# A change to a kernel

A Trainium2 kernel in raw Bass. Each change is traced through the code before it is run; then its result is given, and at the end why.

## The inputs

From the reference program:

~~~python
D_MODEL = 1024
BATCH = 1
SEQ = 256
DEPTH = 1
GRID_W = 64
CTX_LEN = 256
N_Q_HEADS = 8
N_KV_HEADS = 2
HEAD_DIM = 64
GROUP = N_Q_HEADS // N_KV_HEADS
ATTN_DIM = N_Q_HEADS * HEAD_DIM
KV_DIM = N_KV_HEADS * HEAD_DIM
CONV_DIM = D_MODEL - ATTN_DIM
MIX_DIM = ATTN_DIM + CONV_DIM
CONV_K = 3
OFF_K = ATTN_DIM
OFF_V = OFF_K + KV_DIM
OFF_B = OFF_V + KV_DIM
OFF_C = OFF_B + CONV_DIM
OFF_U = OFF_C + CONV_DIM
MIX_IN_DIM = OFF_U + CONV_DIM
D_FF = 2816
N_MOD = 9
ROPE_THETA = 10000.0
Q_BLOCK = 128
ATTN_SCALE = HEAD_DIM ** -0.5
EPS = 1e-6
A_GROUPS = 4
A_GROUP_DIM = 128
A_WIDTH = A_GROUPS * A_GROUP_DIM
CHUNK = 128
N_HEADS = 4
HEAD_DIM_2 = 128
B_WIDTH = N_HEADS * HEAD_DIM_2
KV_LATENT = 256
ROT_DIM = HEAD_DIM_2 // 4
IDX_HEADS = 4
IDX_DIM = 64
IDX_ROT = IDX_DIM // 4
TOPK_MAX = 256
ROPE_THETA_2 = 500000.0
N_BRANCHES = 2
PEER_HEADS = 8
PEER_KEY_DIM = 256
PEER_HALF = PEER_KEY_DIM // 2
N_KEYS = 128
N_EXPERTS = N_KEYS * N_KEYS
PEER_TOPK = 16
PEER_BLOCK = 128
def setup_inputs(seed=0):
    out = dict(first_inputs(seed))
    for name, value in second_inputs(seed + 1).items():
        if name != "x":
            out[name + "_2"] = value
    return out
def setup_inputs(seed=0):
    import zlib
    import numpy as np
    out = dict(_drawn_inputs(seed))
    spreads = {}
    factors = {'norm_ffn1': 3.909,
     'q_norm': 5.591,
     'k_norm': 5.942,
     'attn_out_norm': 3.184,
     'conv_out_norm': 3.26,
     'norm_ffn2': 3.898,
     'norm1_g_2': 2.845,
     'v_norm_g_2': 26.821,
     'v_norm_b_2': 25.757,
     'kv_norm_g_2': 8.0,
     'q_norm_g_2': 8.0,
     'k_norm_g_2': 8.0,
     'norm2_g_2': 37.784,
     'spatial_b_2': 3.754}
    for name, (base, spread) in spreads.items():
        noise = np.random.default_rng([zlib.crc32(name.encode()), seed]).standard_normal(out[name].shape)
        drawn = base * np.exp(spread * noise) if base else spread * noise
        out[name] = __import__('jax').numpy.asarray(drawn.astype(out[name].dtype))
    for name, factor in factors.items():
        out[name] = (out[name] * factor).astype(out[name].dtype)
    return out
~~~

## The kernel

This version passes the check below. Parts that the changes do not touch are left out, as marked.

~~~python
from contextlib import ExitStack
import numpy as np
import concourse.bass as bass
from concourse import mybir
F32 = mybir.dt.float32
U32 = mybir.dt.uint32
I32 = mybir.dt.int32
FR = mybir.dt.float32r
ALU = mybir.AluOpType
ACT = mybir.ActivationFunctionType
AX = mybir.AxisListType.X
EPS = 1e-6
BIG = 1e30
NS = 8
# ... lines 15 to 26 left out
for _n, _w in [("ident", 128), ("pick", 2), ("ones", 128), ("perm2", 128), ("perm3", 128), ("both", 128), ("perm4", 128),
# ... lines 28 to 36 left out
class Tally:
    def __init__(self, sem, step=1):
        self.sem, self.step, self.n, self.value, self.counted = sem, step, 0, {}, False
    def to(self, *name):
        self.n += 1
        self.value[name] = self.n * self.step
        return self.sem, self.step
    def also(self, *name):
        self.value[name] = self.n * self.step
    def at(self, *name):
        return self.sem, self.value[name] if self.counted else self.value.get(name, self.step)
    def now(self):
        return self.sem, self.n * self.step
class Once:
    def __init__(self, e):
        self.e, self.met = e, {}
    def wait_ge(self, sem, value):
        if self.met.get(sem.name, 0) < value:
            self.met[sem.name] = value
            self.e.wait_ge(sem, value)
# ... lines 57 to 66 left out
        self.turn, self.held, self.use, self.i = list(range(6)), set(), {}, 0
# ... lines 68 to 75 left out
        before, self.use[b], self.of[key] = self.use.get(b), key, b
# ... lines 77 to 105 left out
def mix_order():
    out = [("proj", "q", c) for c in range(4)] + [("copy", "q"), ("proj", "kv", 0), ("rope", "q", 0), ("rope", "q", 1)]
    out += [("proj", "kv", 1), ("copy", "k"), ("turn", "q", 0), ("turn", "q", 1), ("sums",), ("rope", "k"), ("proj", "gc", 0),
# ... lines 109 to 114 left out
    for n in range(20):
        if n < 16 and n % 2 == 0:
            out += [("front", n), ("front", n + 1)]
        if 2 <= n < 18:
            out.append(("back", n - 2))
        if n >= 4:
            out.append(("pv", n - 4))
        if due:
            out.append(due.pop(0))
        if fillers:
            out.append(fillers.pop(0))
# ... lines 126 to 167 left out
    work += [("proj", "u", j) for j in range(4)] + [("proj", "g", j) for j in range(16)]
    work += [("proj", "wa", j) for j in range(4)]
    out = [("proj", "qi", 0), ("proj", "qi", 1), ("proj", "ki", 0), ("proj", "ck", 0), ("proj", "ck", 1)]
    for n, s in enumerate(work):
        out += ahead.get(n, []) + [s] + behind.get(n, [])
    return out
MIX = mix_order()
SEC = second_order()
# ... lines 176 to 190 stand in the diff
    for hd, c in ((1, 0), (2, 5), (3, 13), (4, 22), (5, 28), (6, 34), (7, 40)):
        at.update({c + p: ("route", 0, hd, p) for p in range(5)})
    at.update({45 + p: ("route", 1, 0, p) for p in range(5)})
    at.update({50 + p: ("route", 1, 1, p) for p in range(5)})
    for hd in range(2, 8):
        at.update({8 * (hd + 5) + p: ("route", 1, hd, p) for p in range(5)})
    return at
def peer_order(early, later):
# ... lines 199 to 201 left out
    out += [("wo", 0, 0, 1), ("wo out", 0, 0), ("wo out", 0, 1)]
    for d in range(2, 8):
        out += [("wo", 0, d), ("wo out", 0, d)]
    out += [("first",), ("query out", 0, 0, 128), ("sub", 0), ("query out", 1, 0, 128), ("sub", 1), ("norm", 0),
            ("turn_h", 0, 0), ("turn_h", 0, 1), ("route", 0, 0, 2), ("norm out", 0), ("turn_h out", 0, 0), ("turn_h out", 0, 1),
# ... lines 207 to 209 left out
    for j in (2, 3):
        out += [("query", j, 0, 128), ("query out", j, 0, 128)]
# ... lines 212 to 214 left out
    for c in range(128):
        t, k0 = divmod(2 * c, 128)
        out += [("gather", t, k0), ("dot", t, k0)]
        out += extra.get(c, [])
        if c in routes:
            out.append(routes[c])
        if c in (40, 41, 100, 101):
            out.append(("turn_y", c // 64, c % 2))
        out.append(("second", t, k0))
        for s in extra.get(c, []):
            done[s[:2] if s[0] == "query" else s] = c
            out.append((s[0] + " out",) + s[1:])
        if c in routes and routes[c][3] in (0, 3):
            out.append(("exp" if routes[c][3] else "sub out",) + routes[c][1:3])
        if c == 67:
            out.append(("finish", 0))
    out.append(("finish", 1))
    free = [(-1, n) for n in range(early)] + [(max(done[x] for x in keys) + 1, early + i) for i, keys in enumerate(later)]
    buf, use = {}, {}
    for g in range(256):
        t, k = divmod(g, 128)
        at, n = min(free)
        free.remove((at, n))
        if g:
            free.append((g // 2 + 1, n))
        times, before = use.get(n, (0, None))
        buf[t, k] = n, times + 1, before
        use[n] = times + 1, (t, k)
    return out, buf
def program(nc, T, out, dbg=None):
    ctx = ExitStack()
    with ctx:
        def sb(name, shape, dt=F32):
            return ctx.enter_context(nc.sbuf_tensor(name, shape, dt))
        def sem(name):
            return ctx.enter_context(nc.semaphore(name))
        mm, ac, dv, po = (Tally(sem(n)) for n in ("pe_group", "act_result", "dve_result", "pool_result"))
        s_hi, s_lo = sem("high_part"), sem("low_part")
        s_w = [sem(f"weights_in{i}") for i in range(NS)]
# ... lines 254 to 260 stand in the diff
        psum = [ctx.enter_context(nc.psum_tensor(f"ps{i}", [128, 512], F32)) for i in range(8)]
        ring = sb("ring", [128, NS, 1024])
        with ExitStack() as once:
            WR, HR, AR = (once.enter_context(nc.sbuf_tensor(n, [128, w], FR))
                          for n, w in (("WR", 8192), ("HR", 8192), ("AR", 11264)))
        WF, HF, AA = (sb(n, [128, w]) for n, w in (("WF", 8192), ("HF", 8192), ("AF", 11264)))
# ... lines 267 to 272 stand in the diff
        sqf = work[:, 1536:2560]
        Rf = work[:, 2560:3584]
        sg = work[:, 3584:4608].rearrange("p (i t) -> p i t", i=2)
        cv = sb("cv", [128, CVN])
        kc = sb("kc", [128, KCN])
        M = sb("M", [128, 72, 2])
        Mr = sb("Mr", [128, 72, 2])
        co = sb("co", [128, 8, 2])
        m2h = sb("m2h", [128, 8, 2])
        small = sb("small", [128, 64])
        bnb = sb("bnb", [128, 12])
# ... lines 284 to 319 left out
        hs = sb("hs", [128, 128])
# ... lines 321 to 354 left out
        rq = hs[:, 0:8]
# ... lines 356 to 362 left out
        yb_f = AB[:, 0:2048].rearrange("p (h n t) -> p h n t", h=4, n=2)[:, :, 1, :]
        mg = AA[:, 0:2048].rearrange("p (t k c) -> p t k c", t=2, k=8)
        st = small[:, 32:48]
        S2 = 128 ** -0.5
        skw = XT[:, :, 256:512].rearrange("p k (a n) -> p k a n", a=2)
        hN = AA[:, 0:2048].rearrange("p (t d) -> p t d", t=2)
        hF = AA[:, 4096:6144].rearrange("p (k t) -> p k t", k=8)
        rt_ = small[:, 32:34]
# ... lines 371 to 376 stand in the diff
        def pieces(region, *shapes):
            at, res = 0, []
            for shape, dt in shapes:
                n = int(np.prod(shape))
                a = region[:, at:at + n]
                at += n
                assert at <= region.shape[1]
                if dt is not F32:
                    a = a.bitcast(dt)
                res.append(a.rearrange("p (a b) -> p a b", a=shape[0]) if len(shape) == 2 else a)
# ... lines 387 to 390 left out
        top, topi, topf, bpos, ij, ijf, isel = pieces(
            AA[:, 10888:11264], ((2, 16), F32), ((2, 16), U32), ((2, 16), F32), ((16,), U32), ((2, 16), U32), ((2, 16), F32),
            ((2, 16), F32))
        W, TILES = [], {}
        def tile(src, nk, cols, *key):
            at_, parts = 0, []
            while at_ < nk:
                n = min(8, nk - at_)
                parts.append((len(W), at_, n))
                W.append((src[:, at_ * cols:(at_ + n) * cols], n, cols))
                at_ += n
            TILES[key] = parts
        def ffn_tiles(st_, win, wout, rounds):
            for rn, js in enumerate(rounds):
                for j in js:
                    tile(T[win][j], 8, 128, st_, "gate", j)
                    tile(T[win][22 + j], 8, 128, st_, "up", j)
                for d, a, _ in outs(st_, rn):
                    tile(T[wout][d][:, 128 * js[0]:128 * js[0] + 128 * len(js)], len(js), 128, st_, "out", rn, d, a)
# ... lines 410 to 413 left out
        for s in MIX:
            if s[0] == "proj" and s[1] == "q":
                tile(T["miq"][s[2]], 2, 512, "q", s[2])
            elif s[0] == "proj" and s[1] == "kv":
                tile(T["mikv"][s[2]], 4, 256, "kv", s[2])
            elif s[0] == "proj":
                tile(T["mi"][base[s[1]] + s[2]], 8, 128, s[1], s[2])
            elif s[0] == "out":
                tile(T["mo" + s[1]][s[2]], 8, 128, "out", s[1], s[2])
        ffn_tiles("f2", "f2i", "f2o", F2)
        base2 = {"qi": 0, "ki": 2, "ck": 3, "q2": 5, "u": 9, "g": 13}
        for s in SEC:
            if s[0] == "proj" and s[1] == "vA":
                tile(T["w2v"][s[2]], 2, 512, "vA", s[2])
            elif s[0] == "proj":
                src = T["wa"][s[2]] if s[1] == "wa" else T["w2"][base2[s[1]] + s[2]]
                tile(src, 8, 128, s[1], s[2])
        NW = len(W)
        def ring_slot(i):
# ... lines 433 to 438 stand in the diff
        def pair_at(s):
            return 2 * ((NW - 4 + (s - 8) // 2) % NSP) + s % 2
        def last_use(i):
            w, n = RAW[i]
            return ("query", n) if w == "wq" else (w, 1, n)
        def both(at):
# ... lines 445 to 451 stand in the diff
        rings.sort(key=lambda x: x[0][0][0] != "wb")
        later = rings[:2] + [((("gated", 3),), AA[:, 8840:10888])] + rings[2:]
# ... lines 454 to 463 stand in the diff
            return TILES[key][-1][0]
        def halves(m):
            _, nk, cols = W[m]
            return [WS[:, m % NSP, h, 0:nk * cols].rearrange("p (k c) -> p k c", k=nk) for h in range(2)]
        def landed(r):
            return s_w[r % NS], 16 * (r // NS + 1)
        def emptied(key):
            t = ac if ("ps",) + key in ac.value else dv
            return t.at("ps", *key)
        def bank_of(*key):
            return psum[banks.of.get(key, 0)]
# ... lines 475 to 481 stand in the diff
            return mm.at(*LOADS[r])
        def S(k):
            return work[:, 512 * k:512 * k + 512]
        arow = AA[:, 0:8 * 256].rearrange("p (j c) -> p j c", j=8)
        items = [(n // 8, n % 8) for n in range(16)]
        items2 = [(hd, i) for i in range(2) for hd in range(4)]
        KEYS = (128, 256)
        def relu_of(i, p):
            return P2[:, p, :] if i else relu[:, p, :]
        def tensor_program(e):
            q = Once(e)
            banks.restart()
            def bank(*key):
# ... lines 495 to 497 left out
                return psum[b]
# ... lines 499 to 501 left out
            def three(o, l, r, first, last):
                e.matmul(o, l[0], r[0], start=first, stop=False)
                e.matmul(o, l[0], r[1], start=False, stop=False)
                return e.matmul(o, l[1], r[0], start=False, stop=last)
            def two(o, l, r, first, last):
# ... lines 507 to 510 left out
                return x if first else e.matmul(o[:, 0:2 * n], l[0], r[2], start=False, stop=last)
            def project_apart(key, rhs, ready):
                o = bank(*key)
                n = len(rhs)
                for m, k0, nk in TILES[key]:
                    q.wait_ge(s_lo, m + 1)
                    wh, wl = halves(m)
                    for k in range(nk):
                        i = k0 + k
# ... lines 520 to 523 left out
            def project(key, rhs, N, ready):
                o = bank(*key)[:, 0:N]
                n = len(rhs)
                for m, k0, nk in TILES[key]:
                    q.wait_ge(s_lo, m + 1)
                    wh, wl = halves(m)
                    for k in range(nk):
                        i = k0 + k
# ... lines 532 to 545 left out
            for s in OPEN:
                if s[0] == "ada":
# ... lines 548 to 550 left out
                    for which in range(2):
                        r = LOADS.index(("ada", j, which))
                        q.wait_ge(*landed(r))
                        w = ring[:, r % NS, :].rearrange("p (k c) -> p k c", k=8)
# ... lines 555 to 567 left out
                elif s[0] == "warm":
                    for _ in range(s[1]):
                        e.matmul(psum[7][:, 0:256], K("ones"), kc[:, 0:256], start=True, stop=True)
# ... lines 571 to 579 left out
                elif s[0] == "spread":
                    o = psum[bank_index("spread")]
# ... lines 582 to 602 left out
            def ffn(st_, N, rounds):
                for rn, js in enumerate(rounds):
# ... lines 605 to 619 left out
                    for j in js:
                        for w in ("gate", "up"):
                            if st_ == "f1" and j < 2:
                                continue
# ... lines 624 to 642 left out
            for s in MIX:
# ... lines 644 to 668 left out
                elif s[0] == "copy":
# ... lines 670 to 682 left out
                elif s[0] == "front":
                    i, hd = items[s[1]]
                    a = slice(64 * (hd % 2), 64 * (hd % 2) + 64)
# ... lines 686 to 752 left out
            for s in SEC:
# ... lines 754 to 783 left out
                elif s[0] == "rope2":
# ... lines 785 to 787 left out
                    if w == "qi":
                        e.matmul(o[:, 0:256], K("perm3"), qi[:, j, :], start=True, stop=True).then_inc(*mm.to("rope", w, j))
                        continue
                    for n, c in enumerate(("both", "perm4")):
# ... lines 792 to 870 left out
            def whole(key, i, rhs, ks, ready):
                o = (bank(*key) if ks[0] == 0 else bank_of(*key))[:, 0:rhs[0].shape[1]]
                q.wait_ge(*raw_in(i))
                w = raw_at(i).rearrange("p (k c) -> p k c", k=8)
# ... lines 875 to 879 left out
            def query(j, a, z, ks):
                whole(("wq", j, a), 12 + j, [hF[:, k, a:z] for k in range(8)], ks, lambda k: ac.at("hf", z // 128 - 1, k))
            nd = 0
            for s in PEER:
                if s[0] == "gather" and s[1:] == (0, 0):
                    banks.order(range(4))
                if s[0] == "wb":
# ... lines 887 to 889 left out
                    w = raw_at(c).rearrange("p (k c) -> p k c", k=8)
# ... lines 891 to 896 left out
                elif s[0] == "wo":
                    t_, ds = s[1], s[2:]
                    for ks in (range(0, 6), range(6, 8)) if len(ds) > 1 else (range(0, 8),):
                        for d in ds:
                            whole(("wo", t_, d), 4 + d, [mg[:, t_, k, :] for k in range(8)], ks,
                                  lambda k: dv.at("merged", t_, k // 2))
                elif s[0] == "first":
                    query(0, 0, 128, range(0, 8))
                    query(1, 0, 128, range(0, 4))
                elif s[0] == "query":
                    query(s[1], s[2], s[3], range(0, 8))
                elif s[0] == "sub":
# ... lines 909 to 912 left out
                    if s[1] == 0:
                        query(1, 0, 128, range(4, 8))
                elif s[0] == "norm":
                    o = bank("rms", "wo", s[1])
                    for k in range(8):
                        q.wait_ge(*ac.at("sq", "wo", s[1], k))
                        x = e.matmul(o[:, 0:1], sqt[:, k, :], K("ones")[:, 0:1], start=k == 0, stop=k == 7)
                    x.then_inc(*mm.to("rms", "wo", s[1]))
# ... lines 921 to 930 left out
                elif s[0] == "turn_h":
# ... lines 932 to 937 left out
                elif s[0] == "turn_y":
                    _, t_, h = s
                    for k in range(4):
                        q.wait_ge(*dv.at("x2", t_, 4 * h + k))
                        e.matmul(psum[6 - 2 * t_ + h][:, 128 * k:128 * k + 128], xs[4 * h + k][:, 128 * t_:128 * t_ + 128],
                                 K("ident"), start=False, stop=False)
                elif s[0] == "second":
                    _, t_, k0 = s
                    ab = 6 - 2 * t_
                    for k in (k0, k0 + 1):
                        n, times, _ = GB[t_, k]
                        if k == 0:
# ... lines 950 to 956 stand in the diff
                            if h == 0 and k == 127:
                                x.then_inc(*mm.to("row half", t_))
                        x.then_inc(*mm.to("row", t_, k))
                        nd += 1
        def scalar_program(e):
            q = Once(e)
            done = [0]
            def hi(upto):
                while done[0] < min(upto + 1, NW):
# ... lines 966 to 971 left out
                    e.copy(WS[:, m % NSP, 0, 0:nk * cols], ring[:, ring_of(m) % NS, 0:nk * cols]).then_inc(s_hi, 1)
            def hi_for(*key):
                hi(last_tile(*key) + AHEAD)
            def evac(dst, key, src):
                q.wait_ge(*mm.at(*key))
                e.copy(dst, src).then_inc(*ac.to("ps", *key))
# ... lines 978 to 981 left out
            def shifted(key, k, f, ns, sh):
                for s in range(ns):
                    a = slice(256 * s, 256 * s + 256)
# ... lines 985 to 994 left out
            def row_out(j):
                q.wait_ge(*mm.at("ada", j, 1))
                e.copy(arow[:, j, :], bank_of("ada", j)[:, 0:256]).then_inc(*ac.to("ps", "ada", j))
# ... lines 998 to 1019 left out
            def ffn(st_, N, rounds, squares):
                for rn, js in enumerate(rounds):
                    for j in js:
                        hi_for(st_, "up", j)
                        if st_ == "f2":
                            if j >= RAWS:
                                q.wait_ge(*dv.at("f2", "act", j - 4))
                                for w, dst in (("gate", raw_gate(j)), ("up", raw_up(j))):
                                    q.wait_ge(*mm.at(st_, w, j))
                                    e.copy(dst, bank_of(st_, w, j)[:, 256:512]).then_inc(*ac.to("low part", w, j))
# ... lines 1030 to 1039 left out
                            continue
# ... lines 1041 to 1056 left out
            def mix_high(t_, k):
                a = slice(256 * t_, 256 * t_ + 256)
# ... lines 1059 to 1084 left out
            for s in MIX:
# ... lines 1086 to 1090 left out
                elif s[0] == "copy":
                    w, dst = ("q", qN) if s[1] == "q" else ("kv", kvN.rearrange("p (b t) c -> p b (t c)", b=2))
                    q.wait_ge(*mm.at(w, 3 if w == "q" else 1))
                    for b in range(2):
                        e.copy(dst[:, b, :], bank_of(w, b)[:, :]).then_inc(*ac.to("ps", w, b))
# ... lines 1096 to 1103 left out
                elif s[0] == "sums":
                    root(("heads",), hs[:, 0:24])
                elif s[0] == "turn":
                    evac(qT[:, s[2], :] if s[1] == "q" else kT, s, bank_of(*s)[:, :])
                elif s[0] == "front":
# ... lines 1109 to 1112 left out
                    e.activation(Pb[:, n % 4, :], bank_of("s", n)[:, :], ACT.Exp, bias=hs[:, 72 + n:73 + n],
                                 scale=hs[:, 24 + n:25 + n], accum_out=hs[:, 88 + n:89 + n]).then_inc(*ac.to("ps", "s", n))
# ... lines 1115 to 1123 left out
                elif s[0] == "roots":
                    root(("c",), R(0, 1))
                    root(("a", 0), hs[:, 122:123])
                elif s[0] == "cn" and s[1] == 2 and s[2] < 4:
                    k = s[2]
                    q.wait_ge(*dv.at("mixf", k))
                    e.copy(MX[k][0], F[:, k % 3, 0:256]).then_inc(*ac.to("mx hi", k))
                elif s[0] == "an" and s[2] == 0:
                    i = s[1]
                    q.wait_ge(*dv.at("ps", "o", i))
                    e.activation(R(2, 4), aN[:, i, :], ACT.Square, accum_out=hs[:, 120 + i:121 + i]).then_inc(
                        *ac.to("sq", "a", i))
                elif s[0] == "an" and s[1:] == (1, 1):
                    root(("a", 1), hs[:, 123:124])
                elif s[0] == "an" and s[2] == 3:
                    i = s[1]
                    q.wait_ge(*mm.at("turn", "a", i))
                    e.copy(MXR[:, 0, 4:8, 128 * i:128 * i + 128],
                           bank_of("turn", "a", i)[:, :].rearrange("p (j q) -> p j q", j=4)).then_inc(*ac.to("mxa hi", i))
                elif s[0] == "out":
                    hi_for(*s)
                    if s[1:] == ("a", 0):
                        q.wait_ge(*dv.at("f2", "co"))
                        e.copy(raw[0][:, :, 256:258], M[:, 48:56, 0:1].broadcast_to([128, 8, 2])).then_inc(*ac.to("shift hi"))
# ... lines 1148 to 1157 left out
            def squares_f2(d, a):
# ... lines 1159 to 1164 left out
                for key, first, scale, o in (("f2", 0, 1.0, 0), ("f2g", 1, C("g_fin")[:, d:d + 1], 1)):
                    if d == 7:
                        continue
# ... lines 1168 to 1175 left out
            for k in range(8):
# ... lines 1177 to 1179 left out
                e.copy(H256[k][0], F[:, k % 3, 0:256]).then_inc(*ac.to("sec hi", k))
            for s in SEC:
                if s[0] == "proj":
# ... lines 1183 to 1185 left out
                    if w in UNSCALED + ("wa",):
                        continue
                    if w == "q2":
# ... lines 1189 to 1191 left out
                        continue
                    if w == "vA" and j < 3:
                        continue
# ... lines 1195 to 1250 left out
                elif s[0] == "za":
                    c = s[1]
                    q.wait_ge(*po.at("uz", c))
                    e.copy(Hs[:, 0, 0:4, 256 + 128 * c:384 + 128 * c], sg[:, c, :].rearrange("p (g t) -> p g t", g=4)).then_inc(
                        *ac.to("ya hi", c))
            nd = 0
            for s in PEER:
                if s[0] == "wo out":
                    _, t_, d = s
                    a = slice(128 * t_, 128 * t_ + 128)
                    q.wait_ge(*dv.at("x2", t_, d))
                    e.activation(hF[:, d, a], XT[:, d, a], ACT.Copy, scale=C("g_n2")[:, d:d + 1]).then_inc(*ac.to("hf", t_, d))
                    if t_:
                        q.wait_ge(*mm.at("row", 0, 0))
                    e.activation(sqt[:, d, :], XT[:, d, a], ACT.Square).then_inc(*ac.to("sq", "wo", t_, d))
                elif s[0] == "query out":
                    _, j, a, z = s
                    ts = slice(a // 128, z // 128)
                    if z > 128:
                        q.wait_ge(*mm.at("row", 0, 0))
# ... lines 1271 to 1276 left out
                elif s[0] == "norm out":
                    root(("wo", s[1]), rt_[:, s[1]:s[1] + 1])
                elif s[0] == "sub out":
# ... lines 1280 to 1284 left out
                    q.wait_ge(*ac.at("root", "wo", t_))
# ... lines 1286 to 1295 left out
                elif s[0] == "turn_h out":
                    _, t_, h = s
                    q.wait_ge(*mm.at("turn_h", t_, h))
                    q.wait_ge(*ac.at("root", "wo", t_))
                    e.activation(hN[:, t_, 512 * h:512 * h + 512], bank_of("turn_h", t_, h)[:, :], ACT.Copy,
                                 scale=rt_[:, t_:t_ + 1]).then_inc(*ac.to("ps", "turn_h", t_, h))
                    ac.also("turn_h", t_, h)
                elif s[0] == "second":
                    _, t_, k0 = s
                    for ks in alone(t_, k0):
# ... lines 1306 to 1308 left out
                        q.wait_ge(*dv.at("gate", t_, k0 // 16))
                        q.wait_ge(*ac.now())
                        for k in ks:
                            e.activation(av[:, t_, k:k + 1], av[:, t_, k:k + 1], ACT.Copy,
                                         scale=gate[:, t_, k:k + 1]).then_inc(*ac.to("weight", t_, k))
                        for k in ks:
                            if nd >= 8:
                                q.wait_ge(*mm.at("row", *divmod(nd - 8, 128)))
                            q.wait_ge(*ac.at("weight", t_, k))
# ... lines 1318 to 1323 stand in the diff
            def lo(upto):
                while done[0] < min(upto + 1, NW):
                    m = done[0]
                    done[0] += 1
                    _, nk, cols = W[m]
                    q.wait_ge(s_hi, m + 1)
                    e.tensor_tensor(WS[:, m % NSP, 1, 0:nk * cols], ring[:, ring_of(m) % NS, 0:nk * cols],
                                    WS[:, m % NSP, 0, 0:nk * cols].bitcast(F32), ALU.subtract).then_inc(s_lo, 1)
            def lo_for(*key):
                lo(last_tile(*key) + AHEAD)
            def ada_row(i, src, n):
                for s in range(n):
# ... lines 1336 to 1338 left out
                    e.tensor_tensor_reduce(o, src, sbc[:, s, :], 1.0, 0.0, ALU.mult, ALU.add,
                                           Mr[:, i, s:s + 1]).then_inc(*dv.to("ada row", i, s))
# ... lines 1341 to 1384 left out
            def low_shifted(key, k, f, ns, sh):
                for s in range(ns):
                    a = slice(256 * s, 256 * s + 256)
# ... lines 1388 to 1414 left out
            def scaled(j):
# ... lines 1416 to 1423 left out
                for s in range(2):
                    a = slice(256 * s, 256 * s + 256)
# ... lines 1426 to 1444 left out
            def ffn(st_, N, rounds, im, rows, after):
                ns = N // 256
                for rn, js in enumerate(rounds):
                    Ar = act_view(st_, js)
                    for i, j in enumerate(js):
# ... lines 1450 to 1454 left out
                        if st_ == "f2":
                            g_, u_ = raw_gate(j), raw_up(j)
                            og, ou = bank_of(st_, "gate", j), bank_of(st_, "up", j)
                            if j >= RAWS:
# ... lines 1459 to 1468 left out
                                continue
# ... lines 1470 to 1487 left out
                            continue
# ... lines 1489 to 1502 left out
                    for d, a, z in outs(st_, rn):
# ... lines 1504 to 1509 left out
                        for s in range(a // 256, z // 256):
                            o = slice(256 * s, 256 * s + 256)
# ... lines 1512 to 1537 left out
            def mix_scale(t_, k):
                a = slice(256 * t_, 256 * t_ + 256)
# ... lines 1540 to 1544 left out
            def mix_low(t_, k):
                a = slice(256 * t_, 256 * t_ + 256)
# ... lines 1547 to 1616 left out
            for s in MIX:
# ... lines 1618 to 1633 left out
                elif s[0] == "sums":
                    for i in range(2):
                        e.reduce_sum(hs[:, 8 * i:8 * i + 8], F[:, i, :].rearrange("p (h d) -> p h d", h=8), AX).then_inc(
                            *dv.to("sums", i))
                    q.wait_ge(*ac.at("sq", "k"))
                    e.reduce_sum(hs[:, 16:24], F[:, 2, :].rearrange("p (h d) -> p h d", h=8), AX).then_inc(*dv.to("sums", 2))
                    q.wait_ge(*dv.now())
                    e.tensor_scalar(hs[:, 0:24], hs[:, 0:24], 1.0 / 64, EPS, ALU.mult, ALU.add).then_inc(*dv.to("sums", 3))
                    q.wait_ge(*dv.now())
                    e.reciprocal(hs[:, 0:24], hs[:, 0:24]).then_inc(*dv.to("recip", "heads"))
                elif s[0] == "rope":
                    kx = kvN[:, :, 0:128].rearrange("p t (h d) -> p t h d", h=2)
                    q.wait_ge(*ac.at("root", "heads"))
                    for t_ in range(4):
                        e.tensor_tensor(kx[:, t_, :, :], kx[:, t_, :, :],
                                        hs[:, 16 + 2 * t_:18 + 2 * t_].unsqueeze(2).broadcast_to([128, 2, 64]),
                                        ALU.mult).then_inc(*dv.to("k scaled", t_))
                    e.tensor_scalar(hs[:, 24:40], hs[:, 0:16], 0.125, None, ALU.mult).then_inc(*dv.to("scales"))
                    e.tensor_scalar(hs[:, 40:56], hs[:, 0:16], -0.125, None, ALU.mult).then_inc(*dv.to("scales"))
# ... lines 1653 to 1659 left out
                elif s[0] == "front":
                    n = s[1]
                    q.wait_ge(*mm.at("s", n))
                    e.reduce_max(hs[:, 56 + n:57 + n], bank_of("s", n)[:, :], AX).then_inc(*dv.to("max", n))
                    q.wait_ge(*dv.now())
                    e.tensor_tensor(hs[:, 72 + n:73 + n], hs[:, 56 + n:57 + n], hs[:, 40 + n:41 + n], ALU.mult).then_inc(
# ... lines 1666 to 1698 left out
                elif s[0] == "an":
                    _, i, p = s
                    ri, ra_ = hs[:, 104 + 8 * i:112 + 8 * i], hs[:, 122 + i:123 + i]
                    if p == 0:
                        q.wait_ge(*ac.at("ps", "s", 8 * i + 7))
                        e.reciprocal(ri, hs[:, 88 + 8 * i:96 + 8 * i]).then_inc(*dv.to("rsum", i))
# ... lines 1705 to 1709 left out
                    elif p == 1:
                        q.wait_ge(*ac.at("sq", "a", i))
                        e.tensor_scalar(ra_, hs[:, 120 + i:121 + i], 1.0 / 512, EPS, ALU.mult, ALU.add).then_inc(
# ... lines 1713 to 1862 left out
            def gate_wa(c):
# ... lines 1864 to 1866 left out
                for t_ in range(2):
                    a = slice(128 * t_, 128 * t_ + 128)
# ... lines 1869 to 1879 left out
            for s in SEC:
# ... lines 1881 to 1886 left out
                elif s[0] == "roped2":
                    _, w, j = s
                    q.wait_ge(*ac.at("rt", 2))
                    if w == "qi":
                        rope((w, j), qi[:, j, :], bank_of("rope", w, j)[:, 0:256], rt[:, 3, :], rt[:, 2, :], sg[:, j, 0:256])
                        continue
# ... lines 1893 to 2006 left out
            def experts(t_, hd, a, b, *name):
# ... lines 2008 to 2025 left out
                e.tensor_copy(idx[:, t_, 16 * hd + a:16 * hd + b], isel[:, 0, a:b]).then_inc(*dv.to(*name))
            def route(t_, hd, p):
# ... lines 2028 to 2036 left out
                elif p == 2:
# ... lines 2038 to 2045 left out
                    if first:
                        q.wait_ge(*dv.now())
                        positions(0, 8)
                        experts(t_, hd, 0, 8, "idx half")
# ... lines 2050 to 2054 left out
                    q.wait_ge(*dv.now())
                    positions(8 if first else 0, 16)
                elif p == 3:
                    experts(t_, hd, 8 if first else 0, 16, "idx", t_, hd)
                    if 8 * t_ + hd >= 4:
                        q.wait_ge(*dv.at("gate", *divmod(8 * t_ + hd - 4, 8)))
                    if first:
                        q.wait_ge(*ac.at("root", "wo", 0))
                        e.tensor_scalar(small[:, c:c + 1], bs_[:, 0:1], rt_[:, 0:1], -1.0, ALU.mult, ALU.mult).then_inc(
# ... lines 2064 to 2069 stand in the diff
                    q.wait_ge(*dv.now())
                    e.tensor_scalar(gg, gg, small[:, c + 2:c + 3], None, ALU.mult).then_inc(*dv.to("gate", t_, hd))
            for s in PEER:
                if s[0] == "wb out":
                    gate_wb(*s[1:])
                elif s[0] == "wo out":
                    _, t_, d = s
                    x_ = XT[:, d, 128 * t_:128 * t_ + 128]
                    q.wait_ge(*mm.at("wo", t_, d))
                    q.wait_ge(*po.at("x1", d))
                    e.scalar_tensor_tensor(out=x_, in0=bank_of("wo", t_, d)[:, 0:128], scalar=0.5, in1=x_, op0=ALU.mult,
                                           op1=ALU.add).then_inc(*dv.to("ps", "wo", t_, d))
# ... lines 2082 to 2085 left out
                elif s[0] == "norm out":
                    recip(("wo", s[1]), rt_[:, s[1]:s[1] + 1], 1, 1.0 / 1024)
                elif s[0] == "route":
                    route(*s[1:])
                elif s[0] == "dot":
                    _, t_, k0 = s
                    q.wait_ge(*ac.at("turn_h", t_, 1))
                    for k in (k0, k0 + 1):
                        n, times, _ = GB[t_, k]
                        q.wait_ge(s_g[n], 16 * times)
                        u_ = gbuf[n][:, 0:1024]
                        e.tensor_tensor_reduce(u_, u_, hN[:, t_, :], 1.0, 0.0, ALU.mult, ALU.add,
                                               av[:, t_, k:k + 1]).then_inc(*dv.to("dot", t_, k))
                elif s[0] == "finish":
# ... lines 2100 to 2108 stand in the diff
                for k in range(1, n):
                    q.wait_ge(*ac.at("sq", key, k))
                    q.wait_ge(*po.now())
                    e.tensor_tensor(dst, dst, via(k), ALU.add).then_inc(*po.to("sq", key, k))
            e.memset(AA[:, 4096:4352], 0.0).then_inc(*po.to("c rows"))
            for i in range(16, 72):
                s_ = (i - 16) % 3
                if i < 19:
                    q.wait_ge(*dv.at("f1", "h", 6))
                else:
                    q.wait_ge(*dv.at("ada used", i - 3))
                e.dma_start(AB[:, 3072 + 1024 * s_:4096 + 1024 * s_], T["w_adaT"][i]).then_inc(s_a[s_], 16)
# ... lines 2121 to 2149 left out
            e.dma_start(wuk.rearrange("p k c -> p (k c)"), T["wuk"][0]).then_inc(s_uk, 16)
            e.dma_start(wuv.rearrange("p k c -> p (k c)"), T["wuv"][0]).then_inc(s_uk, 16)
# ... lines 2152 to 2171 left out
            for s in PEER:
                if s[0] != "gather":
                    continue
                _, t_, k0 = s
                q.wait_ge(*(dv.at("idx half") if (t_, k0) < (0, 8) else dv.at("idx", t_, k0 // 16)))
                for k in (k0, k0 + 1):
                    n, times, before = GB[t_, k]
                    if before:
                        q.wait_ge(*mm.at("row", *before))
                    elif n >= NE:
                        for x in later[n - NE][0]:
                            if x[0] == "query":
                                q.wait_ge(*mm.at("wq", x[1], 128 if x[1] < 8 else 0))
                            else:
# ... lines 2186 to 2193 stand in the diff
            e.dma_start(kc[:, 0:KC["ones"][1]], T["kcst"][:, 0:KC["ones"][1]]).then_inc(s_c, 16)
            r = 0
            for n in BEGIN:
                if n == "x":
                    for k in range(0, 8, 2):
                        e.dma_start(XT[:, k:k + 2, :], T["xT"][:, k:k + 2, :]).then_inc(s_x[k // 2], 16)
                    continue
                if n == "c":
                    for i, name in enumerate(("c", "cctx")):
                        e.dma_start(sbc[:, i, :], T[name].partition_broadcast(128)).then_inc(s_sb, 16)
                    continue
                for which in range(1 if isinstance(n, str) else 2):
                    if r >= NS:
                        q.wait_ge(*start_used(r - NS))
                    src = W[LOADS[r][1]][0] if isinstance(n, str) else T["w_ada"][8 * (1 - which) + n]
                    e.dma_start(ring[:, r % NS, :], src).then_inc(s_w[r % NS], 16)
                    r += 1
            first_mo = TILES["gb", 0][0][0]
            for m in range(4, NW):
                src, nk, cols = W[m]
                r = NA + m
                if m == 6:
                    e.dma_start(kc[:, KC["ones"][1]:KCN], T["kcst"][:, KC["ones"][1]:KCN]).then_inc(s_c3, 16)
                if m == first_mo:
                    q.wait_ge(*dv.at("M", 8))
                    for i, n in enumerate(("vg", "vb", "bs")):
                        e.dma_start(bc[:, i, :], T[n].partition_broadcast(128)).then_inc(s_c2, 16)
                    e.dma_start(aon, T["aon"].partition_broadcast(128)).then_inc(s_aon, 16)
                    e.dma_start(wsp, T["wsp"]).then_inc(s_c2, 16)
                    e.dma_start(posi, T["pos"].partition_broadcast(128)).then_inc(s_c2, 16)
                if r - NS < len(LOADS):
                    q.wait_ge(*start_used(r - NS))
# ... lines 2226 to 2233 stand in the diff
                    q.wait_ge(*mm.at("w", NW - 4 + (i - 8) // 2))
                elif i < 24:
                    q.wait_ge(*mm.at("w", NW - 1))
                else:
                    q.wait_ge(*mm.at(RAW[s_][0], 1, RAW[s_][1]))
                e.dma_start(raw_at(i), T[w][n]).then_inc(s_raw[s_], 16)
                if i == 15:
                    q.wait_ge(*dv.at("ps", "wa", 3))
                    e.dma_start(skw, T["sk"]).then_inc(s_k, 16)
# ... lines 2243 to 2248 stand in the diff
        programs = (tensor_program, scalar_program, vector_program, pool_program, sync_program)
        for p in programs:
            p(Blank())
        for t in tallies:
            t.n, t.counted = 0, True
        block = ctx.enter_context(nc.Block())
        @block.tensor
        def _(e):
            tensor_program(e)
# ... lines 2258 to 2269 left out
def constants():
# ... lines 2271 to 2289 left out
    put("both", np.tile(np.eye(128, dtype=f)[:, 0:64], (1, 2)))
# ... lines 2291 to 2293 left out
    a = np.repeat(a.astype(np.float64), 2, axis=1)
# ... lines 2295 to 2320 left out
def layout(i):
    def cols(v):
        v = np.asarray(v)
        return v.reshape(-1, 128).T
# ... lines 2325 to 2343 left out
    xc = np.concatenate([i["x"][0], i["ctx"][0]], 0).T.reshape(8, 128, 512).transpose(1, 0, 2)
    sk = i["peer_subkeys_2"][0].reshape(16, 128, 128).transpose(2, 0, 1)
    return {
# ... lines 2347 to 2351 left out
        "w_adaT": i["w_ada"][0].T.reshape(72, 128, 1024), "c": i["c"][0], "cctx": i["c_ctx"], "f1i": tiles(i["w_ffn1_in"][0]), "f1o": tiles(i["w_ffn1_out"][0]),
# ... lines 2353 to 2355 left out
        "w2": tiles(w2r), "w2v": wide(w2[:, 512:1024], 512),
        "wuk": tiles(i["w_uk_2"][0]), "wuv": tiles(i["w_uv_2"][0]),
        "wa": pairs(i["w_a_out_2"][0]), "wb": pairs(i["w_b_out_2"][0]), "wo": tiles(i["w_o_2"][0]),
        "wq": tiles(i["peer_wq_2"][0]),
        "sk": sk.reshape(128, 8, 2, 128),
        "puv": np.concatenate([i["peer_u_2"][0], i["peer_v_2"][0]], 1),
    }
DBG = {}
def kernel(**inputs):
# ... lines 2365 to 2371 stand in the diff
        arrays[f"in_{name}"] = a
        T[name] = nc.dram_tensor(f"in_{name}", a.shape, mybir.dt.from_np(a.dtype), kind="ExternalInput").ap()
    out = nc.dram_tensor("out_0", (256, 1024), F32, kind="ExternalOutput").ap()
    dbg = {n: nc.dram_tensor("dbg_" + n, s, d, kind="ExternalOutput").ap() for n, (s, d) in DBG.items()}
    program(nc, T, out, dbg)
    r = _run(nc, [arrays], core_ids=[0])
    return r.results[0]["out_0"].reshape(1, 256, 1024)
~~~

## The check

Each version is built for the chip and then run in the instruction-level simulator with its race detector on. The run must end, and the outputs must be finite and agree with the reference within bounds. A version can fail by a data race, a semaphore race, a deadlock, NaN or inf, wrong values, a read of memory that it has not written, or a refusal by the build. The simulator fills memory that was never written with NaN and refuses most reads of bytes that still belong to an earlier tile.

## Change 1, to the kernel above

~~~diff
--- before.py
+++ after.py
@@ -176,15 +176,16 @@
 def alone(t, k0):
     return [(k0,), (k0 + 1,)] if (t, k0) == (1, 126) else [(k0, k0 + 1)]
 RAW = [("wb", c) for c in range(4)] + [("wo", d) for d in range(8)] + [("wq", j) for j in range(16)]
+SLOTS = 27
 def raw_slot(i):
-    return i if i < 24 else i - 20
+    return i if i < SLOTS else i - SLOTS + 4
 def beside():
-    at = {1: [("query", 4, 0, 128)], 2: [("query", 5, 0, 128)], 11: [("query", 6, 0, 128)], 12: [("query", 7, 0, 128)],
-          13: [("norm", 1)], 14: [("turn_h", 1, 0), ("turn_h", 1, 1)]}
-    at.update({3 + d: [("wo", 1, d)] for d in range(8)})
-    at.update({15 + j: [("query", j, 128, 256)] for j in range(4)})
-    at.update({20 + 2 * j: [("query", 4 + j, 128, 256)] for j in range(4)})
-    at.update({19 + 2 * j: [("query", 8 + j, 0, 256)] for j in range(8)})
+    at = {0: [("query", 4, 0, 128), ("query", 5, 0, 128)], 9: [("query", 6, 0, 128)], 10: [("query", 7, 0, 128)],
+          11: [("norm", 1)], 12: [("turn_h", 1, 0), ("turn_h", 1, 1)]}
+    at.update({1 + d: [("wo", 1, d)] for d in range(8)})
+    at.update({13 + j: [("query", j, 128, 256)] for j in range(4)})
+    at.update({18 + 2 * j: [("query", 4 + j, 128, 256)] for j in range(4)})
+    at.update({17 + 2 * j: [("query", 8 + j, 0, 256)] for j in range(8)})
     return at
 def choice():
     at = {}
@@ -254,7 +255,7 @@
         s_a = [sem(f"ada_rows_in{i}") for i in range(3)]
         s_c, s_c2, s_c3, s_sb = (sem(n) for n in ("vectors_in", "gating_consts_in", "consts_in", "c_rows_in"))
         s_x = [sem(f"x_in{i}") for i in range(4)]
-        s_raw = [sem(f"whole_weights_in{i}") for i in range(24)]
+        s_raw = [sem(f"whole_weights_in{i}") for i in range(SLOTS)]
         s_uk, s_k, s_out, s_aon = sem("wuk_wuv_in"), sem("subkeys_in"), sem("out_stored"), sem("attn_out_gain_in")
         tallies = (mm, ac, dv, po)
         banks = Banks()
@@ -267,6 +268,7 @@
         WS = WR[:, :].rearrange("p (s h c) -> p s h c", s=NSP, h=2)
         Hs = HR[:, :].rearrange("p (h k t) -> p h k t", h=2, k=8)
         XT = sb("XT", [128, 8, 512])
+        spare = sb("spare", [128, 3072])
         AB = sb("AB", [128, 6144])
         work = sb("work", [128, 4608])
         F = work[:, 0:1536].rearrange("p (i t) -> p i t", i=3)
@@ -371,6 +373,7 @@
         sqt = AB[:, 3072:4096].rearrange("p (k c) -> p k c", k=8)
         qp = AB[:, 0:4096].rearrange("p (t j c) -> p t j c", t=2, j=16)
         idx = AB[:, 4096:4352].bitcast(U32).rearrange("p (a b) -> p a b", a=2)
+        idx2 = hs[:, 16:20].bitcast(U32)
         gate = AB[:, 4352:4608].rearrange("p (a b) -> p a b", a=2)
         av = AB[:, 4608:4864].rearrange("p (a b) -> p a b", a=2)
         D = AB[:, 4864:5888].rearrange("p (s c) -> p s c", s=8)
@@ -433,6 +436,8 @@
             return (16 + NW + i) % NS
         def raw_at(i):
             s = raw_slot(i)
+            if s > 23:
+                return spare[:, 1024 * s - 24576:1024 * s - 23552]
             if s > 15:
                 return HF[:, 1024 * s - 16384:1024 * s - 15360]
             return ring[:, ring_slot(s), :] if s < 8 else WF[:, 1024 * pair_at(s):1024 * pair_at(s) + 1024]
@@ -445,7 +450,7 @@
             return tuple(last_use(max(i for i in range(28) if place(i) == (at[0], at[1] + n))) for n in range(2))
         def place(i):
             s = raw_slot(i)
-            return ("HF", s - 16) if s > 15 else ("ring", ring_slot(s)) if s < 8 else ("WF", pair_at(s))
+            return ("spare", s - 24) if s > 23 else ("HF", s - 16) if s > 15 else ("ring", ring_slot(s)) if s < 8 else ("WF", pair_at(s))
         gbuf = [AB[:, 2048:4096], work[:, 0:2048], work[:, 2048:4096], AA[:, 2048:4096], AA[:, 6144:8192]]
         NE = len(gbuf)
         rings = [(both(("ring", 2 * i)), ring[:, 2 * i:2 * i + 2, :].rearrange("p s c -> p (s c)")) for i in range(4)]
@@ -454,10 +459,13 @@
         for i in range(4):
             later.append((both(("WF", 2 * i)), WF[:, 2048 * i:2048 * i + 2048]))
             later.append((both(("HF", 2 * i)), HF[:, 2048 * i:2048 * i + 2048]))
+        later.append((both(("spare", 0)), spare[:, 0:2048]))
         later.append((tuple(("query", j) for j in range(16)), AA[:, 4096:6144]))
         gbuf += [x[1] for x in later]
         NB = len(gbuf)
         s_g = [sem(f"row_in{i}") for i in range(NB)]
+        s_v = [sem(f"last_value_in{i}") for i in range(2)]
+        puv2 = T["puv"].rearrange("e (h d) -> (e h) d", h=2)
         PEER, GB = peer_order(NE, [x[0] for x in later])
         NA = 16
         def last_tile(*key):
@@ -475,7 +483,7 @@
         def ring_of(m):
             return LOADS.index(("w", m)) if m < 4 else NA + m
         def raw_in(i):
-            return s_raw[raw_slot(i)], 16 * (1 + i // 24)
+            return s_raw[raw_slot(i)], 16 * (1 + i // SLOTS)
         def start_used(r):
             if LOADS[r][0] == "w":
                 return s_lo, LOADS[r][1] + 1
@@ -950,7 +958,10 @@
                             for b in (ab, ab + 1):
                                 q.wait_ge(*emptied(banks.use[b]))
                         q.wait_ge(*ac.at("diag", t_, k))
-                        q.wait_ge(s_g[n], 16 * times)
+                        if (t_, k0) == (1, 126):
+                            q.wait_ge(s_v[k - k0], 16)
+                        else:
+                            q.wait_ge(s_g[n], 16 * times)
                         for h in range(2):
                             x = e.matmul(psum[ab + h][:, :], D[:, nd % 8, :], gbuf[n][:, 1024 + 512 * h:1536 + 512 * h],
                                          start=k == 0, stop=k == 127)
@@ -1318,6 +1329,9 @@
                             e.activation(D[:, nd % 8, :], K("ident"), ACT.Copy, scale=av[:, t_, k:k + 1]).then_inc(
                                 *ac.to("diag", t_, k))
                             nd += 1
+                elif s == ("finish", 1):
+                    q.wait_ge(*mm.at("row", 1, 127))
+                    e.copy(hN[:, 1, 768:1024], psum[5][:, 256:512]).then_inc(*ac.to("last y"))
         def vector_program(e):
             q = Once(e)
             done, ada, junked = [0], [16], []
@@ -2064,6 +2078,12 @@
                             *dv.to("nbest", t_, hd))
                     else:
                         e.tensor_scalar(small[:, c:c + 1], bs_[:, 0:1], -1.0, None, ALU.mult).then_inc(*dv.to("nbest", t_, hd))
+                    if (t_, hd) == (1, 7):
+                        q.wait_ge(*dv.at("idx", 1, 7))
+                        e.tensor_scalar(idx2[:, 0:2], idx[:, 1, 126:128], 1, None, ALU.logical_shift_left).then_inc(
+                            *dv.to("last u"))
+                        q.wait_ge(*dv.now())
+                        e.tensor_scalar(idx2[:, 2:4], idx2[:, 0:2], 1, None, ALU.bitwise_or).then_inc(*dv.to("last v"))
                 elif p == 4:
                     q.wait_ge(*ac.at("gexp", t_, hd))
                     e.reciprocal(small[:, c + 2:c + 3], small[:, c + 1:c + 2]).then_inc(*dv.to("gsum"))
@@ -2100,9 +2120,9 @@
                     t_ = s[1]
                     ab = 6 - 2 * t_
                     for h in range(2):
-                        a = slice(512 * h, 512 * h + 512)
+                        n = 256 if (t_, h) == (1, 1) else 512
                         q.wait_ge(*(mm.at("row", t_, 127) if h else mm.at("row half", t_)))
-                        e.tensor_copy(hN[:, t_, a], psum[ab + h][:, :]).then_inc(*dv.to("y", t_, h))
+                        e.tensor_copy(hN[:, t_, 512 * h:512 * h + n], psum[ab + h][:, 0:n]).then_inc(*dv.to("y", t_, h))
         def pool_program(e):
             q = Once(e)
             def add_squares(key, n, dst, via):
@@ -2186,8 +2206,16 @@
                                 q.wait_ge(*(dv.at("merged", 1, 3) if x[0] == "gated" else mm.at(*x)))
                     else:
                         q.wait_ge(*mm.at("turn_h", 0, 1))
-                    e.indirect_dma_start(gbuf[n], None, T["puv"], bass.IndirectOffsetOnAxis(
-                        ap=idx[:, t_, k:k + 1], axis=0)).then_inc(s_g[n], 16)
+                    if (t_, k0) == (1, 126):
+                        q.wait_ge(*dv.at("last v"))
+                        e.indirect_dma_start(gbuf[n][:, 0:1024], None, puv2, bass.IndirectOffsetOnAxis(
+                            ap=idx2[:, k - k0:k - k0 + 1], axis=0)).then_inc(s_g[n], 16)
+                    else:
+                        e.indirect_dma_start(gbuf[n], None, T["puv"], bass.IndirectOffsetOnAxis(
+                            ap=idx[:, t_, k:k + 1], axis=0)).then_inc(s_g[n], 16)
+            for i in range(2):
+                e.indirect_dma_start(gbuf[GB[1, 126 + i][0]][:, 1024:2048], None, puv2, bass.IndirectOffsetOnAxis(
+                    ap=idx2[:, 2 + i:3 + i], axis=0)).then_inc(s_v[i], 16)
         def sync_program(e):
             q = Once(e)
             e.dma_start(cv[:, :], T["cvec"]).then_inc(s_c, 16)
@@ -2226,8 +2254,12 @@
                 else:
                     q.wait_ge(s_lo, m - NS + 1)
                 e.dma_start(ring[:, r % NS, 0:nk * cols], src).then_inc(s_w[r % NS], 16)
+            for i in range(24, SLOTS):
+                e.dma_start(raw_at(i), T[RAW[i][0]][RAW[i][1]]).then_inc(s_raw[i], 16)
             for i, (w, n) in enumerate(RAW):
                 s_ = raw_slot(i)
+                if 24 <= i < SLOTS:
+                    continue
                 if i < 8:
                     q.wait_ge(s_lo, NW - NS + i + 1)
                 elif i < 16:
@@ -2243,6 +2275,8 @@
             for t_ in range(2):
                 for h in range(2):
                     q.wait_ge(*dv.at("y", t_, h))
+                    if (t_, h) == (1, 1):
+                        q.wait_ge(*ac.at("last y"))
                     a = slice(512 * h, 512 * h + 512)
                     e.dma_start(out[128 * t_:128 * t_ + 128, a], hN[:, t_, a]).then_inc(s_out, 16)
             q.wait_ge(s_out, 64)
@@ -2365,7 +2399,7 @@
     import concourse.bacc as _bacc
     from concourse.bass_utils import run_bass_kernel_spmd as _run
     lay = layout({k: np.asarray(v) for k, v in inputs.items()})
-    nc = _bacc.Bacc("TRN2", target_bir_lowering=False, num_devices=1)
+    nc = _bacc.Bacc("TRN2", target_bir_lowering=False, num_devices=1, dynamic_dma_scratch_size=4096)
     arrays, T = {}, {}
     for name, a in lay.items():
         a = np.ascontiguousarray(a)
~~~

### Trace

1. The diff in order:
   - `SLOTS = 27` and `raw_slot` remap the whole weights: 24 to 26 get their own slots and 27 goes to slot 4.
   - `beside()` moves the extra products two trips earlier.
   - `s_raw` grows to 27. A `spare` tensor [128, 3072] is new, and `idx2` lies on `hs[:, 16:20]`.
   - `raw_at`, `place`, `raw_in` and `later` learn about `spare`.
   - `s_v` (two semaphores) and `puv2` are new.
   - `second` at (1, 126) waits on `s_v`.
   - Scalar gains a copy of `psum[5][:, 256:512]`, and vector's last copy shrinks to 256 columns.
   - Vector builds `idx2`. Pool splits the last two gathers into u and v halves.
   - Sync loads slots 24 to 26 early and waits for `"last y"`.
   - The DMA scratch becomes 4096.

2. Slots. For i = 0, 16 and 23, `raw_slot` is unchanged. For i = 24, 25 and 26 it gives 24, 25 and 26, at spare columns 0, 1024 and 2048, ending at 3072. For i = 27 it gives 27 - 27 + 4 = 4.
   - `raw_in(26)` is 16 * (1 + 0) = 16. `raw_in(27)` is `s_raw[4]` at 32.
   - Sync's loop skips 24 to 26, and i = 27 takes the else branch with `RAW[4]` = ("wo", 0), so it waits on `mm.at("wo", 1, 0)`, the last reader of slot 4. The counts agree.

3. Do the early spare loads overwrite anything? `spare` is a fresh tensor. Its first other writer is a gather through `later`, whose condition is `both(("spare", 0))` = queries 12 and 13. Pool then waits `mm.at("wq", 12, 0)` and `mm.at("wq", 13, 0)`, and these wait for the loads through `raw_in`. Closed by that chain.

4. Ring pairs whose last use changed: slots 5, 6 and 7 now end with ("wo", 1, 1..3). `done` gets these keys from the extras, since only queries are shortened to `s[:2]`. Pool's final else calls `mm.at(*x)` with ("wo", 1, d), the name that `whole` is given. No missing key is visible.

5. `beside()` by hand. Trip 0 holds queries 4 and 5; 1 to 8 hold wo(1, d); 9 and 10 queries 6 and 7; 11 the norm; 12 the turns; 13 to 16 second halves of queries 0 to 3; 18, 20, 22, 24 those of 4 to 7; 17 to 31 odd the queries 8 to 15. No key is written twice.
   - Routes: head 2 at trip 5 needs queries 4 and 5 (trip 0). Head 3 at 13 needs 6 and 7 (9, 10). Head 7 at 40 needs 14 and 15 (29, 31). All come first.

6. Does the earlier work clash with aliases? `sqt` is AB[3072:4096], inside `gbuf[0]` = AB[2048:4096]. wo out (1, 0) is emitted at the end of trip 1 and waits on `mm.at("row", 0, 0)`, from trip 0. `if g:` keeps buffer 0 from being handed out again.
   - `qp` for t = 1, j = 8 starts at AB 3072, over `sqt`. Query 8 (trip 17) follows the norm (trip 11) on TensorE, where matmuls complete in program order.
   - Query 6 writes AB[768:896], on `yb_f`, and follows wo(1, 7), which waits on `"merged"`. Ordered.

7. PSUM in trip 0: two queries plus a possible route product use at most three of the four banks 0 to 3. Their earlier users empty before the trip in program order. The allocator body is left out, but no cycle shows.

8. Space. `spare` adds 3072 * 4 = 12288 bytes; the scratch falls from the default 16384 to 4096, freeing 12288. The new `hs` view costs nothing. The remaining growth is nil. Whether a 4 KiB ring suits these gathers is something the Trainium skill does not say; one gather carries 128 rows.

9. Last gathers. `puv2` row 2e is u of expert e and row 2e + 1 is v. `idx2[:, 0:2]` is idx shifted left by 1, and `idx2[:, 2:4]` is that or 1, with waits on `"idx", 1, 7` and on `dv.now()` between. Both are 32-bit integer bit operations, which raw-bit mode keeps exact.
   - Pool waits on `dv.at("last v")` before the first u gather; that count also covers the later v gathers.
   - Other uses of `hs[:, 16:20]` in this phase, if any, fall in left-out lines; the printed ones are the much earlier head sums.

10. v halves. Target columns 1024:2048 had their old reader waited for by `before` at the u gather, earlier on Pool. The dot writes only 0:1024. TensorE waits `s_v[0]` or `s_v[1]` at 16, one DMA each, so no increment can be mistaken for another. `s_g[n]` still receives 16 per use.

11. The final evacuation. For t = 1, `ab` = 6 - 2 = 4, so h = 1 is `psum[5]`. Vector: `q.wait_ge(*mm.at("row", 1, 127))`, then `tensor_copy` of `psum[5][:, 0:256]`. Scalar: the same wait, then `e.copy(hN[:, 1, 768:1024], psum[5][:, 256:512])`.
    - Can these overlap? Both are released by one increment, and neither waits on the other. Vector's h = 0 copy of `psum[4]` waits only on `"row half"`, but may still run a little past; nothing forces it to.
    - Each psum tensor is 512 fp32 columns, one 2 KiB bank, and both copies cover all 128 partitions. Disjoint columns do not help: the Trainium skill's PSUM page states that a ScalarE read and a VectorE read on one bank and quadrant at once raise `PSUM_COLLISION`, even on disjoint columns, and must be kept apart by semaphore per bank.

12. The output side is ordered: sync waits on both `"y"` and `"last y"` before storing columns 512:1024. SBUF halves 512:768 and 768:1024 are disjoint. The dots that read `hN` for t = 1 precede row 127 through `"diag"`.

13. Weighing: slots, early loads, split gathers and semaphores close. The open fault is step 11, two engines reading bank 5 from the same release with no order between them. The doubt is whether the race detector counts two reads of disjoint columns; by the chip's rule they conflict. The forecast is a PSUM bank conflict at the last evacuation.

Verdict before the run: it fails with a data race (chance of passing: 45 in 100).

### Result

The version failed with a data race.

~~~text
PsumBankConflict: PSUM bank conflict (core 0): Activation READ(ps5) and the earlier DVE READ(ps5) both use PSUM bank 5, partitions 0-31, and nothing orders them: the earlier instruction is DVE instruction #2075 and engine Activation is only synchronized with DVE instructions through #2073.
Prior Instruction I-10238 : DVE TensorCopy wait:S[pe_group]>=721 out=[dt.float32@AF_set+1536:[[11264, 128], [1, 256]]] in=[dt.float32@ps5_set:[[512, 128], [1, 256]]]  update:S[dve_result]++1
Current Instruction I-12932 : ACT TensorCopy wait:S[pe_group]>=721 out=[dt.float32@AF_set+1792:[[11264, 128], [1, 256]]] in=[dt.float32@ps5_set+256:[[512, 128], [1, 256]]]  update:S[act_result]++1
~~~

## Trying a fix

Step 11 found it: DVE instruction I-10238 and ACT instruction I-12932 both wait for `pe_group` >= 721 and read `ps5`, bank 5; Activation is synchronized with DVE only through #2073, not #2075. One bank per engine keeps the copies unordered; a wait between halves would serialize them.

~~~diff
--- before.py
+++ after.py
@@ -1332,5 +1332,5 @@
                 elif s == ("finish", 1):
                     q.wait_ge(*mm.at("row", 1, 127))
-                    e.copy(hN[:, 1, 768:1024], psum[5][:, 256:512]).then_inc(*ac.to("last y"))
+                    e.copy(hN[:, 1, 512:1024], psum[5][:, :]).then_inc(*ac.to("last y"))
         def vector_program(e):
             q = Once(e)
@@ -2120,8 +2120,8 @@
                     t_ = s[1]
                     ab = 6 - 2 * t_
-                    for h in range(2):
-                        n = 256 if (t_, h) == (1, 1) else 512
+                    for h in range(2 - t_):
+                        a = slice(512 * h, 512 * h + 512)
                         q.wait_ge(*(mm.at("row", t_, 127) if h else mm.at("row half", t_)))
-                        e.tensor_copy(hN[:, t_, 512 * h:512 * h + n], psum[ab + h][:, 0:n]).then_inc(*dv.to("y", t_, h))
+                        e.tensor_copy(hN[:, t_, a], psum[ab + h][:, :]).then_inc(*dv.to("y", t_, h))
         def pool_program(e):
             q = Once(e)
@@ -2275,7 +2275,5 @@
             for t_ in range(2):
                 for h in range(2):
-                    q.wait_ge(*dv.at("y", t_, h))
-                    if (t_, h) == (1, 1):
-                        q.wait_ge(*ac.at("last y"))
+                    q.wait_ge(*(ac.at("last y") if (t_, h) == (1, 1) else dv.at("y", t_, h)))
                     a = slice(512 * h, 512 * h + 512)
                     e.dma_start(out[128 * t_:128 * t_ + 128, a], hN[:, t_, a]).then_inc(s_out, 16)
~~~

Vector now reads only `psum[4]` in the last finish, and Scalar alone reads `psum[5]` after row 127, so no two engines read one bank there. Sync takes the last store's wait from `"last y"`, because `"y", 1, 1` no longer exists. Scalar now also writes columns 512:768, whose dot readers precede row 127 as for 768:1024. The fault stood near the end; what remains is mainly the stores and the comparison of values from the split gathers. Chance of passing: 88 in 100.

The patched version passed the check.

The run confirms that bank 5 no longer has two unordered readers and that the outputs agree with the reference; the patched version was not run on a chip. The patch cures the fault: Scalar alone reads `psum[5]`, with no wait added between the two engines. It gives up the split of that bank's 512 columns, so Scalar copies them all after row 127. No other printed place needs the same repair.

## Why change 1 failed

Two engines that touch one PSUM bank in the same quadrant must be ordered by semaphore, reads against reads included; the Trainium skill's PSUM page states this. Before the change, the vector program alone evacuated both banks of each `finish`, so no second engine read them. A chip would be harmed where the reads overlap: that page reports `PSUM_COLLISION` and wrong read data for colliding ScalarE and VectorE reads.

The trace in hindsight. The forecast was right, by the right cause, and step 11 decided it. The result settles the doubt in step 13: the detector does count two reads of disjoint columns.

Step 1 is false in "moves the extra products two trips earlier" as a statement about all of them: `("query", 4, 0, 128)` goes from trip 1 to trip 0, one trip; the others move two. Step 4 leaves slot 4 out of its list of changed last uses: that slot's last use moves from query 12 to query 15, since `raw_slot` now sends 27 there instead of 24.

Step 7 rested on the left-out allocator body, and step 9 left other uses of `hs[:, 16:20]` open to left-out lines. Step 8 left the smaller DMA scratch open. The patched version leaves all three alone and passed the check, so none of them fails in the simulator; that says nothing of a chip.

To carry over. When a PSUM evacuation is split between ScalarE and VectorE, check that the halves lie in different banks or quadrants, or that one engine waits for the other; disjoint columns of one bank do not separate them, even for two reads.
